# A change to a kernel

A Trainium2 kernel in raw Bass. Each change is traced through the code before it is run; then its result is given, and at the end why.

## The inputs

From the reference program:

~~~python
D_MODEL = 1024
BATCH = 1
SEQ = 512
DEPTH = 1
DEC_BATCH = 8
DEC_SEQ = 8
PAST_LEN = 4096
PAGE_SIZE = 128
H_M = 4
DH_M = D_MODEL // (2 * H_M)
W_M = H_M * DH_M
H_F = 8
DH_F = D_MODEL // (2 * H_F)
W_F = H_F * DH_F
D_MIX = W_M + W_F
N_IN = 4 * W_M + 2 * H_M + 3 * W_F + H_F
D_FF = -(-8 * D_MODEL // (3 * 256)) * 256
CHUNK = 128
Q_BLOCK = 128
FOX_F_BIAS = 4.0
EPS = 1e-6
kernel_name = 'hymba_mlstm_fox_decode_step'
_drawn_inputs = setup_inputs
def setup_inputs(seed: int = 0) -> dict:
    key = jax.random.key(seed)
    ks = jax.random.split(key, 24)
    n_pages = PAST_LEN // PAGE_SIZE
    n_pool = (DEC_BATCH * n_pages * 5) // 4
    nrm = lambda kk, shape, s=1.0: s * jax.random.normal(kk, shape, jnp.float32)
    return {
        'x_prompt': nrm(ks[0], (BATCH, SEQ, D_MODEL)),
        'x_sample': nrm(ks[1], (DEC_BATCH, DEC_SEQ, D_MODEL)),
        'cache_fox_k': nrm(ks[2], (DEPTH, n_pool, PAGE_SIZE, H_F, DH_F)),
        'cache_fox_v': nrm(ks[3], (DEPTH, n_pool, PAGE_SIZE, H_F, DH_F)),
        'cache_fox_logf': jax.nn.log_sigmoid(nrm(ks[4], (DEPTH, n_pool, PAGE_SIZE, H_F)) + FOX_F_BIAS),
        'page_table': jax.random.permutation(ks[5], n_pool)[: DEC_BATCH * n_pages].reshape(DEC_BATCH, n_pages).astype(jnp.int32),
        'state_mlstm_C': nrm(ks[6], (DEPTH, DEC_BATCH, H_M, DH_M, DH_M), 0.5),
        'state_mlstm_n': nrm(ks[7], (DEPTH, DEC_BATCH, H_M, DH_M), 0.5),
        'state_mlstm_m': nrm(ks[8], (DEPTH, DEC_BATCH, H_M)),
        'norm_mix_g': 1.0 + nrm(ks[9], (DEPTH, D_MODEL), 0.01),
        'w_in': nrm(ks[10], (DEPTH, D_MODEL, N_IN), D_MODEL ** -0.5),
        'b_m_igate': nrm(ks[11], (DEPTH, H_M), 0.1),
        'b_m_fgate': jnp.linspace(3.0, 6.0, H_M)[None, :] + nrm(ks[12], (DEPTH, H_M), 0.1),
        'b_f_fgate': FOX_F_BIAS + nrm(ks[13], (DEPTH, H_F), 0.1),
        'mlstm_head_g': 1.0 + nrm(ks[14], (DEPTH, W_M), 0.01),
        'w_out': nrm(ks[15], (DEPTH, D_MIX, D_MODEL), D_MIX ** -0.5),
        'norm_ffn_g': 1.0 + nrm(ks[16], (DEPTH, D_MODEL), 0.01),
        'w_gate': nrm(ks[17], (DEPTH, D_MODEL, D_FF), D_MODEL ** -0.5),
        'w_up': nrm(ks[18], (DEPTH, D_MODEL, D_FF), D_MODEL ** -0.5),
        'w_down': nrm(ks[19], (DEPTH, D_FF, D_MODEL), D_FF ** -0.5),
        'norm_final_g': 1.0 + nrm(ks[20], (D_MODEL,), 0.01),
    }
def setup_inputs(seed=0):
    import zlib
    import numpy as np
    out = dict(_drawn_inputs(seed))
    spreads = {}
    factors = {'cache_fox_logf': 3.644,
     'norm_mix_g': 2.931,
     'mlstm_head_g': 8.0,
     'norm_ffn_g': 8.0,
     'norm_final_g': 5.872}
    for name, (base, spread) in spreads.items():
        noise = np.random.default_rng([zlib.crc32(name.encode()), seed]).standard_normal(out[name].shape)
        drawn = base * np.exp(spread * noise) if base else spread * noise
        out[name] = jnp.asarray(drawn.astype(out[name].dtype))
    for name, factor in factors.items():
        out[name] = (out[name] * factor).astype(out[name].dtype)
    return out
~~~

## The kernel

This version passes the check below. Parts that the changes do not touch are left out, as marked.

~~~python
from contextlib import ExitStack
import numpy as np
import concourse.bass as bass
from concourse import mybir
F32 = mybir.dt.float32
F32R = mybir.dt.float32r
I32 = mybir.dt.int32
ALU = mybir.AluOpType
ACT = mybir.ActivationFunctionType
AX = mybir.AxisListType
P = 128
D = 1024
KT = D // P
SEQ, DB, DS = 512, 8, 8
NS = DB * DS
T = SEQ + NS
TH = T // 2
ST = SEQ // P
HM, DM = 4, 128
HF, DF = 8, 64
NJ = HF // 2
DFF = 2816
FT = DFF // P
PAGES, PAGE = 32, 128
PC = 4
NCH = PAGES // PC
CH = NCH + 1
PAST = PAGES * PAGE
EPS = 1e-6
NEG = -1e30
ROWS_F, ROWS_FF = 32, 64
GR = ROWS_FF + HF
QM, KM, VM, OM, QF, KF, VF = 0, 4, 8, 12, 16, 20, 24
NT_IN = 28
WT = KT * P
WSLOT = 2 * WT
ROUNDS = (12, 10)
U0_OUT = NT_IN
U0_FF = NT_IN + KT
H_AT, X_AT, W_AT = 0, 2 * KT * T, 3 * KT * T
PT_AT = W_AT + 6 * WT
ROWS_AT = PT_AT + NT_IN * T
ACT_AT = W_AT + 6 * WSLOT
STAGE_AT = ACT_AT + 2 * ROUNDS[0] * T
ARENA = STAGE_AT + 2 * T + 448
HALF, OTHER_HALF = range(0, PC // 2), range(PC // 2, PC)
K_AHEAD = 2
OUT_EARLY = 7
def constants():
# ... lines 50 to 55 left out
    block = np.zeros((P, DB))
    block[:NS] = s6 // DS == np.arange(DB)[None, :]
    new_mask = np.full((P, DB, NS), NEG)
    for b in range(DB):
# ... lines 60 to 83 left out
WIDE_COLS = 3 * P + NS + DB + DB * NS + 2 * P + NS + 2 * HM - 1
ROW_COLS = HM * P + HF * P + NS + 2 * T
def build(nc, A):
    ctx = ExitStack()
    with ctx:
        def sb(name, shape, dt=F32):
            return ctx.enter_context(nc.sbuf_tensor(name, shape, dt))
        def sem(name):
            return ctx.enter_context(nc.semaphore(name))
        PS = ctx.enter_context(nc.psum_tensor("PS", [P, 8, 512], F32))
# ... lines 94 to 148 left out
        at = [0]
        def take(words):
            at[0] += words
            assert at[0] <= ARENA, at[0]
            return arena[:, at[0] - words:at[0]]
        def rounded(name, words):
            at[0] += words
            assert at[0] <= ARENA, at[0]
            return nc.alloc_sbuf_tensor_at(name, [P, words], F32R, offset=base + 4 * (at[0] - words))[:, :]
        at[0] = H_AT
        h_hi = rounded("h_hi", KT * T).rearrange("p (k t) -> p k t", k=KT)
        h_lo = rounded("h_lo", KT * T).rearrange("p (k t) -> p k t", k=KT)
        at[0] = H_AT
        y = take(KT * T).rearrange("p (k t) -> p k t", k=KT)
# ... lines 163 to 165 left out
        at[0] = W_AT
        w_raw_in = [take(WT) for _ in range(2)]
        w_hi_in = [rounded(f"w_hi_in{i}", WT) for i in range(2)]
        w_lo_in = [rounded(f"w_lo_in{i}", WT) for i in range(2)]
        assert at[0] == PT_AT
        PT = take(NT_IN * T).rearrange("p (n t) -> p n t", n=NT_IN)
# ... lines 172 to 226 left out
        at[0] = W_AT
        w_raw = [take(WSLOT) for _ in range(2)]
        w_hi = [rounded(f"w_hi{i}", WSLOT) for i in range(2)]
        w_lo = [rounded(f"w_lo{i}", WSLOT) for i in range(2)]
        assert at[0] == ACT_AT
        act_hi = rounded("act_hi", ROUNDS[0] * T).rearrange("p (n t) -> p n t", n=ROUNDS[0])
        act_lo = rounded("act_lo", ROUNDS[0] * T).rearrange("p (n t) -> p n t", n=ROUNDS[0])
        stage = take(2 * T).rearrange("p (a t) -> p a t", a=2)
        bscr = nc.dram_tensor("bias_scratch", [DB, HF, PAST], F32, kind="Internal").ap()
        names = """wide_in const_in x_in0 x_in1 x_in2 x_in3 x_again small_in state_in idx_in lg_in w_in0 w_in1
# ... lines 237 to 239 left out
            gate_evac gate_step gate_act rows_ready rows_act wg_used page_step page_sum page_done
            unit_done gate_done tile_evac silu_done act_ready act_hi_done act_done wh_ready wl_ready nh_ready nhi_ready mixed sig_ready qk_scaled new_copied
            nat_done nat_out_v nat_out_s cat_done cat_evac newb_ready
            mb_done mb_evac wm_ready nq_ready vw_ready gated mg_ready me_ready ms_done mst_ready mnd_done mint_done num_out hn_ready
# ... lines 244 to 248 left out
        S = {n: sem(n) for n in names}
# ... lines 250 to 256 left out
        def pair(b):
            return PS[:, b:b + 2, 0:TH]
        def halves(ap):
            return ap.rearrange("p (a t) -> p a t", a=2)
        def stepped(ap, offset, dims):
            return bass.AP(ap.tensor, ap.offset + offset, [ap.ap[0], *dims])
        def hold_here(eng):
            eng.sem_inc(S["passed"], 1)
        def pages(eng, ring, sems, cache, b, c, part=range(PC)):
            hold_here(eng)
            slot = c % 4
            for g in part:
                pg = eng.value_load(ptab[0:1, bass.ds(b * PAGES + c * PC + g, 1)], min_val=0,
                                    max_val=A["npool"] - 1)
                dst = ring[slot][:, g]
                if cache is A["K"]:
                    dst = dst.rearrange("p j k -> p (j k)")
                eng.dma_start(dst, cache[bass.ds(pg, 1), :, :].rearrange("a p n -> p (a n)"))\
                   .then_inc(sems[slot], 16)
        blk = ctx.enter_context(nc.Block())
        @blk.sync
        def _(sp):
# ... lines 279 to 287 left out
            sp.dma_start(nst[:, :, :], A["n"]).then_inc(S["small_in"], 16)
            def stream(slots, src, n, words, u0, then=lambda: None):
                def load(i, s):
                    v = i * 2 + (u0 + s - 1)
                    if not (isinstance(i, int) and v < 1):
                        sp.wait_ge(S["wl_ready"], v)
                    a = src[i * 2 + s] if isinstance(i, int) else \
                        src[bass.ds(i * 2 + s, 1), :, :].rearrange("a p n -> p (a n)")
                    sp.dma_start(slots[s][:, 0:words], a).then_inc(w_in[s], 16)
                for s in range(2):
                    load(0, s)
                then()
                with sp.Fori(1, n // 2) as i:
                    for s in range(2):
                        load(i, s)
            stream(w_raw_in, A["win"], NT_IN, WT, 0)
            sp.wait_ge(S["unit_done"], NT_IN)
            sp.dma_start(ctm[:, :, :, :], A["C"]).then_inc(S["state_in"], 16)
            def load_keys(b, c):
                if c >= 4:
                    sp.wait_ge(S["sc_done"], b * CH + c - 3)
                elif not (isinstance(b, int) and b == 0):
                    sp.wait_ge(S["sc_done"], (b - 1) * CH + c + 5)
                pages(sp, kring, k_in, A["K"], b, c, HALF if isinstance(b, int) and b == 0 else range(PC))
            def load_bias(b, par, wait):
                if wait:
                    sp.wait_ge(S["sc_evac"], (b - 1) * CH)
                for h in range(HF):
                    src = bass.AP(bscr.tensor, b * (HF * PAST) + h * PAST, [[0, DS], [1, PAST]])
                    sp.dma_start(bias[par][h * DS:(h + 1) * DS, :], src).then_inc(bias_in[par], 16)
# ... lines 318 to 322 left out
            sp.wait_ge(S["mmix"], HM)
            load_bias(0, 0, False)
            load_bias(1, 1, False)
            sp.wait_ge(S["fo_done"], HF * ST)
            sp.wait_ge(S["fo_evac"], HF)
# ... lines 328 to 331 left out
            def batch(b, next_par):
                for c in range(NCH):
                    load_keys(b, c)
                    if c == 3 and next_par is not None:
                        load_bias(b + 1, next_par, True)
            batch(1, 0)
# ... lines 338 to 340 left out
            batch(DB - 2, 1)
            batch(DB - 1, None)
            for c in range(NCH):
                sp.wait_ge(S["pv_done"], (DB - 1) * CH + c - 3 if c >= 4 else (DB - 2) * CH + c + 5)
# ... lines 345 to 347 left out
            def x_again():
                sp.wait_ge(S["mixed"], KT)
                sp.dma_start(xT[:, :, :], A["x"]).then_inc(S["x_again"], 16)
            stream(w_raw, A["wout"], KT, WT, U0_OUT, x_again)
            u0 = U0_FF
            for r, n in enumerate(ROUNDS):
                stream(w_raw, A[f"wgu{r}"], n, 2 * WT, u0)
                stream(w_raw, A[f"wdown{r}"], KT, n * P, u0 + n)
                u0 += n + KT
            for kt in range(KT):
# ... lines 358 to 361 left out
        def _(pool):
# ... lines 363 to 366 left out
            pool.wait_ge(S["idx_in"], 16)
            def split_low(i, s, raw, hi, lo, words, u0):
                u = i * 2 + (u0 + s)
                pool.wait_ge(S["wh_ready"], u + 1)
                nc.gpsimd.tensor_tensor(lo[s][:, 0:words], raw[s][:, 0:words], hi[s][:, 0:words].bitcast(F32),
                                        ALU.subtract).then_inc(S["wl_ready"], 1)
            def split_lows(n, raw, hi, lo, words, u0, first=0):
                with pool.Fori(first, n // 2) as i:
                    for s in range(2):
                        split_low(i, s, raw, hi, lo, words, u0)
            for s in range(2):
                split_low(0, s, w_raw_in, w_hi_in, w_lo_in, WT, 0)
            pool.wait_ge(S["nh_ready"], KT)
            for half in range(2):
                nc.gpsimd.indirect_dma_start(
                    lg[:, half, :, :].rearrange("p h k -> p (h k)"), None, A["logf"],
                    bass.IndirectOffsetOnAxis(ap=pidx[:, half:half + 1], axis=0)).then_inc(S["lg_in"], 16)
            split_lows(NT_IN, w_raw_in, w_hi_in, w_lo_in, WT, 0, first=1)
            pool.wait_ge(S["page_done"], 1)
            for b in range(DB):
# ... lines 387 to 399 left out
            for h in range(HM):
                if h:
                    pool.wait_ge(S["ct_done"], 2 * h)
                p.tensor_scalar(wm[0:NS, :], block_of[0:NS, :], cat[0:NS, ST, h:h + 1], None, ALU.mult)\
                    .then_inc(S["wm_ready"], 1)
                pool.wait_ge(S["wm_ready"], h + 1)
# ... lines 406 to 422 left out
            def first_keys(c):
                if c >= 4:
                    pool.wait_ge(S["sc_done"], c - 3)
                pages(pool, kring, k_first, A["K"], 0, c, OTHER_HALF)
# ... lines 427 to 432 left out
            def queries(b, par):
                if not (isinstance(b, int) and b < 2):
                    pool.wait_ge(S["sc_done"], (b - 1) * CH)
                for p2 in range(2):
                    rows = slice(p2 * DF, p2 * DF + DF)
                    dst = stepped(qbd[rows, par, :, :], p2 * DS, [[NS + 2 * DS, NJ], [1, DS]])
                    nc.gpsimd.tensor_copy(dst, qf_new[rows, :, bass.ds(b * DS, DS)]).then_inc(S["q_ready"], 1)
# ... lines 440 to 447 left out
            def batch(b, par):
                for c in range(NCH):
                    if c >= 4:
                        pool.wait_ge(S["pv_done"], b * CH + c - 3)
                    elif not (isinstance(b, int) and b == 0):
                        pool.wait_ge(S["pv_done"], (b - 1) * CH + c + 5)
                    pages(pool, vring, v_in, A["V"], b, c, HALF if isinstance(b, int) and b == DB - 1 else range(PC))
                    if c == 2 and par is not None:
                        queries(b + 2, par)
            batch(0, 0)
            batch(1, 1)
            with pool.Fori(1, DB // 2 - 1) as i:
                batch(2 * i, 0)
                batch(2 * i + 1, 1)
            batch(DB - 2, None)
            batch(DB - 1, None)
            split_lows(KT, w_raw, w_hi, w_lo, WT, U0_OUT)
            u0 = U0_FF
            for n in ROUNDS:
                split_lows(n, w_raw, w_hi, w_lo, 2 * WT, u0)
                split_lows(KT, w_raw, w_hi, w_lo, n * P, u0 + n)
                u0 += n + KT
        @blk.scalar
        def _(act):
            a = nc.scalar
            def root(n):
                act.wait_ge(S["sq_used"], KT * (n + 1))
                a.activation(halves(rb[:, :]), pair(4), ACT.Sqrt, bias=epsc[:, 0:1], scale=1.0 / D)\
                    .then_inc(S["root_done"], 1)
            act.wait_ge(S["zeroed"], 2)
            root(0)
            def split_high(u, s, raw, hi, words, first=False):
                act.wait_ge(w_in[s], (u - s) * 8 + 16)
                if not first:
                    act.wait_ge(S["unit_done"], u - 1)
                    act.wait_ge(S["wl_ready"], u - 1)
                a.copy(hi[s][:, 0:words], raw[s][:, 0:words]).then_inc(S["wh_ready"], 1)
            def normalised(n):
                for kt in range(KT):
                    act.wait_ge(S["nh_ready"], n * KT + kt + 1)
                    a.copy(h_hi[:, kt, :], sq[:, kt % 2, :]).then_inc(S["nhi_ready"], 1)
            split_high(0, 0, w_raw_in, w_hi_in, WT, True)
            split_high(1, 1, w_raw_in, w_hi_in, WT, True)
            normalised(0)
            act.wait_ge(S["gate_step"], 1)
            a.activation(ge, gu, ACT.Exp).then_inc(S["gate_act"], 1)
            act.wait_ge(S["gate_step"], 3)
            a.activation(gu, gu, ACT.Ln).then_inc(S["gate_act"], 1)
            def projected(i, ahead):
                for t in range(4):
                    u = i * 4 + t
                    if t < ahead:
                        split_high(u + 2, t % 2, w_raw_in, w_hi_in, WT)
                    act.wait_ge(S["unit_done"], u + 1)
                    dst = PT[:, bass.ds(u, 1), :].rearrange("p a (g t) -> p (a g) t", g=2)
                    a.copy(dst, pair(2 * t)).then_inc(S["tile_evac"], 1)
# ... lines 504 to 523 left out
            def head_rows(h):
                act.wait_ge(S["mb_done"], h + 1)
                if h >= 2:
                    act.wait_ge(S["hn_ready"], h - 1)
                a.activation(halves(nmb), pair(0), ACT.Copy, scale=-1.0).then_inc(S["mb_evac"], 1)
                a.copy(wib[:, h % 2, :], PS[:, 1, TH:TH + NS]).then_inc(S["mb_evac"], 1)
            def square_head(h):
                act.wait_ge(S["hn_ready"], h + 1)
                act.wait_ge(S["num_out"], h + 1)
                a.activation(hs[:, h, :], mixT[:, h, :], ACT.Square).then_inc(S["squared"], 1)
# ... lines 534 to 564 left out
            def fox_biases(h):
                act.wait_ge(S["fb_done"], h + 1)
                if h:
                    act.wait_ge(S["f_max"], ST * h)
                a.copy(ncb, PS[:, 0, :]).then_inc(S["fb_evac"], 1)
# ... lines 570 to 594 left out
            def sample(b):
                first = isinstance(b, int) and b == 0
                for c in range(CH + 1):
                    if c < CH:
                        n = NS if c == NCH else PC * PAGE
                        if c == 0:
                            act.wait_ge(S["mx_ready"], b + 1)
                            if not first:
                                act.wait_ge(S["sum_read"], b)
                        if not (first and c < 3):
                            act.wait_ge(S["pt_done"], b * CH + c - 2)
                        a.activation(probs[0:NS, c % 3, 0:n], scores[0:NS, c * 512:c * 512 + n], ACT.Exp,
                                     bias=snm[:, 1:2], accum_out=ssum[:, c:c + 1]).then_inc(S["p_ready"], 1)
                    if c >= 1:
                        d = c - 1
                        act.wait_ge(S["pt_done"], b * CH + d + 1)
                        if not (first and d < 3):
                            act.wait_ge(S["pv_done"], b * CH + d - 2)
                        rows, g = (P, PC) if d < NCH else (NS, 1)
                        a.copy(p_t[d % 3][0:rows, 0:g, 0:NS],
                               PS[0:rows, 3 + d % 3, 0:g * NS].rearrange("p (g c) -> p g c", g=g))\
                            .then_inc(S["ph_ready"], 1)
                    if c < NCH:
                        if isinstance(b, int) and b == DB - 1:
                            act.wait_ge(v_in[c % 4], 16 * PC * 2 * b + 8 * PC * (c // 4 + 1))
                            act.wait_ge(v_last[c % 4], 8 * PC * (c // 4 + 1))
                        else:
                            act.wait_ge(v_in[c % 4], 16 * PC * (2 * b + (c // 4 + 1)))
                        if c >= 2:
                            act.wait_ge(S["pv_done"], b * CH + c - 1)
                        elif not first:
                            act.wait_ge(S["pv_done"], b * CH + c - 2)
                        for g in (0, 2):
                            a.copy(v_hi[c % 2][:, g:g + 2, :], vring[c % 4][:, g:g + 2, :])\
                                .then_inc(S["vh_ready"], 1)
            sample(0)
            with act.Fori(1, DB - 1) as b:
                sample(b)
            sample(DB - 1)
            def mixed_highs(tiles):
                for kt in tiles:
                    a.copy(h_hi[:, kt, :], mixT[:, kt, :]).then_inc(S["nhi_ready"], 1)
            def split_highs(n, words, u0, first=0):
                with act.Fori(first, n // 2) as i:
                    for s in range(2):
                        split_high(i * 2 + (u0 + s), s, w_raw, w_hi, words)
            act.wait_ge(S["sc_done"], DB * CH)
            mixed_highs(range(HM))
            act.wait_ge(S["pt_done"], DB * CH)
            for s in range(2):
                split_high(U0_OUT + s, s, w_raw, w_hi, WT)
            act.wait_ge(S["pv_done"], DB * CH)
            act.wait_ge(S["ot_evac"], 2 * DB)
            mixed_highs(range(HM, KT))
            split_highs(KT, WT, U0_OUT, first=1)
            split_high(U0_FF, 0, w_raw, w_hi, 2 * WT)
            split_high(U0_FF + 1, 1, w_raw, w_hi, 2 * WT)
            root(1)
            normalised(1)
            u0, f0 = U0_FF, 0
            for r, n in enumerate(ROUNDS):
                def hidden(i, ahead, u0=u0, f0=f0):
                    for t in range(2):
                        m = i * 2 + t
                        if ahead:
                            split_high(m + (u0 + 2), t, w_raw, w_hi, 2 * WT)
                        act.wait_ge(S["gate_done"], m + (f0 + 1))
                        if not (f0 == 0 and isinstance(i, int) and i == 0):
                            act.wait_ge(S["act_done"], m + (f0 - 1))
                        a.activation(halves(stage[:, t, :]), pair(4 * t), ACT.Silu).then_inc(S["silu_done"], 1)
                        act.wait_ge(S["act_ready"], m + (f0 + 1))
                        a.copy(act_hi[:, bass.ds(m, 1), :].rearrange("p a t -> p (a t)"), stage[:, t, :])\
                            .then_inc(S["act_hi_done"], 1)
                hidden(0, True)
                with act.Fori(1, n // 2 - 1) as i:
                    hidden(i, True)
                hidden(n // 2 - 1, False)
                split_highs(KT, n * P, u0 + n)
                u0 += n + KT
                f0 += n
                if r + 1 < len(ROUNDS):
                    split_high(u0, 0, w_raw, w_hi, 2 * WT)
                    split_high(u0 + 1, 1, w_raw, w_hi, 2 * WT)
            root(2)
        @blk.vector
        def _(dve):
            v = nc.vector
            def square(kt, u, t):
                if not (isinstance(u, int) and u < 2):
                    dve.wait_ge(S["sq_used"], u - 1)
                x_tile = xT[:, bass.ds(kt, 1), :].rearrange("p a t -> p (a t)")
                v.tensor_tensor(stage[:, t, :], x_tile, x_tile, ALU.mult).then_inc(S["sq_ready"], 1)
            def norm(n, highs):
                dve.wait_ge(S["root_done"], n + 1)
                v.reciprocal(rb, rb).then_inc(S["rinv_done"], 1)
                dve.wait_ge(S["rinv_done"], n + 1)
                def scaled(kt, out, done):
                    v.scalar_tensor_tensor(out=out, in0=xT[:, kt, :],
                                           scalar=gains[:, n * KT + kt:n * KT + kt + 1],
                                           in1=rb, op0=ALU.mult, op1=ALU.mult).then_inc(S[done], 1)
                def low_half(kt):
                    dve.wait_ge(S["nhi_ready"], highs + kt + 1)
                    v.tensor_tensor(h_lo[:, kt, :], sq[:, kt % 2, :], h_hi[:, kt, :].bitcast(F32), ALU.subtract)\
                        .then_inc(S["h_ready"], 1)
                if n == 2:
                    for kt in range(KT):
                        scaled(kt, y[:, kt, :], "y_ready")
                    return
                for kt in range(KT):
                    if kt >= 2:
                        low_half(kt - 2)
                        dve.wait_ge(S["h_ready"], n * KT + kt - 1)
                        if n == 0:
                            dve.wait_ge(S["wg_used"], kt - 1)
                    scaled(kt, sq[:, kt % 2, :], "nh_ready")
                low_half(KT - 2)
                low_half(KT - 1)
            for kt in range(KT):
                if kt % 2 == 0:
                    dve.wait_ge(x_in[kt // 2], 16)
                square(kt, kt, kt % 2)
            dve.wait_ge(S["wide_in"], 16)
            dve.wait_ge(S["const_in"], 2 * 16)
            norm(0, 0)
            st = [0]
            def step(ins):
                st[0] += 1
                ins.then_inc(S["gate_step"], 1)
                dve.wait_ge(S["gate_step"], st[0])
            dve.wait_ge(S["small_in"], 5 * 16)
            dve.wait_ge(S["wg_used"], KT)
            v.tensor_scalar(halves(gx), PS[0:GR, 6:8, 0:TH], gbias[:, 0:1], None, ALU.add)\
                .then_inc(S["gate_evac"], 1)
            dve.wait_ge(S["gate_evac"], 1)
            step(v.scalar_tensor_tensor(out=gu, in0=gx, scalar=-1.0, in1=gx, op0=ALU.mult, op1=ALU.min))
            dve.wait_ge(S["gate_act"], 1)
            step(v.tensor_scalar(gu, ge, 1.0, None, ALU.add))
            step(v.tensor_scalar(gd, gu, 1.0, None, ALU.subtract))
            dve.wait_ge(S["gate_act"], 2)
            step(v.tensor_tensor(gu, gu, ge, ALU.mult))
# ... lines 735 to 738 left out
            step(v.tensor_tensor(gu, gu, ge, ALU.add))
            step(v.tensor_scalar(gd, gx, 0.0, None, ALU.min))
            step(v.tensor_tensor(gd, gd, gu, ALU.subtract))
            v.tensor_copy(li, gx[0:HM, :])
# ... lines 743 to 756 left out
            v.tensor_tensor(dec[:, :], mst[:, :], m_last[:, :, DS - 1], ALU.subtract)
            v.tensor_scalar(nml[:, :], m_top[:, SEQ - 1:SEQ], -1.0, None, ALU.mult)
            a0_new = a0[:, SEQ:T].rearrange("p (b q) -> p b q", b=DB)
            v.tensor_tensor(a0_new, a0_new, m_last[:, :, DS - 1:DS].broadcast_to([HM, DB, DS]), ALU.subtract)
            v.tensor_copy(mout[:, 0:1], mt[:, SEQ - 1:SEQ])
            v.tensor_copy(mout[:, 1:1 + DB], mt[:, SEQ:T].rearrange("p (b q) -> p b q", b=DB)[:, :, DS - 1])
            step(v.tensor_tensor_scan(ncf[:, :], keep[:, :], lff[:, :], 0.0, ALU.mult, ALU.add))
            v.tensor_scalar(ncf[:, :], ncf[:, :], -1.0, None, ALU.mult).then_inc(S["rows_ready"], 1)
            dve.wait_ge(S["lg_in"], 32)
            for half in range(2):
# ... lines 767 to 771 left out
            dve.wait_ge(S["tile_evac"], KM + HM)
            v.tensor_scalar(PT[:, KM:KM + HM, :], PT[:, KM:KM + HM, :], DM ** -0.5, None, ALU.mult)\
                .then_inc(S["qk_scaled"], 1)
            dve.wait_ge(S["tile_evac"], QF + NJ)
            v.tensor_scalar(PT[:, QF:QF + NJ, :], PT[:, QF:QF + NJ, :], DF ** -0.5, None, ALU.mult)\
                .then_inc(S["qk_scaled"], 1)
            dve.wait_ge(S["qk_scaled"], 2)
# ... lines 779 to 795 left out
            R = ROWS_F + HM
# ... lines 797 to 808 left out
            def mstep(ins):
                mdv[0] += 1
                ins.then_inc(S["mdv"], 1)
                dve.wait_ge(S["mdv"], mdv[0])
            def weigh(h, i):
                n = h * (ST + 1) + i
                rows, w = (P, SEQ - i * P) if i < ST else (NS, NS)
                dve.wait_ge(S["me_ready"], n + 1)
                dve.wait_ge(S["ms_done"], n + 1)
                if n >= 2:
                    dve.wait_ge(S["mnd_done"], n - 1)
                v.tensor_tensor(mstt[0:rows, n % 2, 0:w], PS[0:rows, 4 + n % 2, 0:w], me[0:rows, n % 2, 0:w],
                                ALU.mult).then_inc(S["mst_ready"], 1)
            def states(h):
                v.tensor_tensor(ctm[:, h], ctm[:, h], decb[:, h, :].unsqueeze(2).broadcast_to([P, DB, P]), ALU.mult)
                mstep(v.tensor_tensor(nnew[:, h, :], nst[:, h, :], decb[:, h, :], ALU.mult))
                dve.wait_ge(S["ct_done"], 2 * h + 2)
                c2 = ctm[:, h].rearrange("p (a b) v -> p a (b v)", a=2)
                v.tensor_tensor(c2, PS[:, 2:4, :], c2, ALU.add)
                dve.wait_ge(S["ctp_out"], h + 1)
                v.tensor_tensor(nnew[:, h, :], ctp[:, h, DM + 1:], nnew[:, h, :], ALU.add)\
                    .then_inc(S["ct_out"], 1)
# ... lines 831 to 877 left out
            def fstep(ins):
                fd[0] += 1
                ins.then_inc(S["f_dve"], 1)
                dve.wait_ge(S["f_dve"], fd[0])
            for h in range(HF):
# ... lines 883 to 885 left out
                for i in range(ST):
# ... lines 887 to 892 left out
                    if i:
                        fstep(v.tensor_tensor_reduce(scp[:, i, 0:lo], PS[:, 1 + i, 0:lo], ncb[:, 0:lo], 1.0,
                                                     NEG, ALU.add, ALU.max, fmx[:, 1, i:i + 1]))
                        fstep(v.tensor_tensor(fmx[:, 0, i:i + 1], fmx[:, 0, i:i + 1], fmx[:, 1, i:i + 1], ALU.max))
                    v.tensor_scalar(fmx[:, 2, i:i + 1], fmx[:, 0, i:i + 1], -1.0, None, ALU.mult)\
                        .then_inc(S["f_max"], 1)
                for i in range(ST):
                    dve.wait_ge(S["f_exp"], h * ST + i + 1)
                    fstep(v.reciprocal(fmx[:, 4, i:i + 1], fmx[:, 3, i:i + 1]))
                    v.tensor_scalar(pp[:, i, 0:(i + 1) * P], pp[:, i, 0:(i + 1) * P], fmx[:, 4, i:i + 1], None,
                                    ALU.mult).then_inc(S["f_pn"], 1)
            dve.wait_ge(S["new_copied"], 3)
# ... lines 905 to 910 left out
            def score(b, par, c):
# ... lines 912 to 915 left out
                dve.wait_ge(S["sc_done"], b * CH + c + 1)
                if not (isinstance(b, int) and b == 0):
                    dve.wait_ge(S["p_ready"], (b - 1) * CH + c + 1)
                if c < NCH:
# ... lines 920 to 926 left out
            def low_values(b, c):
                for g in (0, 2):
                    dve.wait_ge(S["vh_ready"], b * (2 * NCH) + (2 * c + g // 2 + 2))
                    v.tensor_tensor(v_lo[c % 4][:, g:g + 2, :], vring[c % 4][:, g:g + 2, :],
                                    v_hi[c % 2][:, g:g + 2, :].bitcast(F32), ALU.subtract)\
                        .then_inc(S["vl_ready"], 1)
            def low_probs(b, c):
                rows, g = (P, PC) if c < NCH else (NS, 1)
                dve.wait_ge(S["ph_ready"], b * CH + c + 1)
                v.tensor_tensor(p_t[c % 3][0:rows, 0:g, NS:2 * NS],
                                PS[0:rows, 3 + c % 3, 0:g * NS].rearrange("p (g c) -> p g c", g=g),
                                p_t[c % 3][0:rows, 0:g, 0:NS].bitcast(F32), ALU.subtract)\
                    .then_inc(S["pl_ready"], 1)
            def sample(b, par, qk, pv, ot):
                for c in range(CH):
                    if qk:
                        score(b, par, c)
                    if pv and c >= 1:
                        low_probs(b - 1, c - 1)
                    if pv and c < NCH:
                        low_values(b - 1, c)
                    if ot and c == 2:
                        dve.wait_ge(S["ot_done"], b - 1)
                        for p2 in range(2):
                            rows = slice(p2 * DF, p2 * DF + DF)
                            src = stepped(PS[rows, 7, 0:NJ * NS], p2 * DS, [[NS + 2 * DS, NJ], [1, DS]])
                            v.tensor_copy(mixT[rows, NJ:2 * NJ, bass.ds((b - 2) * DS + SEQ, DS)], src)\
                                .then_inc(S["ot_evac"], 1)
                if qk:
                    dve.wait_ge(S["sc_evac"], (b + 1) * CH)
                    v.tensor_reduce(smx[:, NCH:CH], scores[0:NS, PAST:PAST + NS], AX.X, ALU.max)\
                        .then_inc(S["max_step"], 1)
                    dve.wait_ge(S["max_step"], b * 2 + 1)
                    v.tensor_reduce(snm[:, 0:1], smx[:, :], AX.X, ALU.max).then_inc(S["max_step"], 1)
                    dve.wait_ge(S["max_step"], b * 2 + 2)
                    v.tensor_scalar(snm[:, 1:2], snm[:, 0:1], -1.0, None, ALU.mult).then_inc(S["mx_ready"], 1)
                if pv:
                    low_probs(b - 1, NCH)
                    dve.wait_ge(S["p_ready"], b * CH)
                    v.tensor_reduce(sri[0:NS, 0:1], ssum[:, :], AX.X, ALU.add).then_inc(S["sum_read"], 1)
                    dve.wait_ge(S["sum_read"], b * 1)
                    v.reciprocal(sri[0:NS, 1:2], sri[0:NS, 0:1])
                    v.reciprocal(sri[NS:2 * NS, 1:2], sri[0:NS, 0:1]).then_inc(S["sum_ready"], 1)
                    dve.wait_ge(S["sum_ready"], b * 1)
                    dve.wait_ge(S["pv_done"], b * CH)
                    if ot:
                        dve.wait_ge(S["ot_done"], b - 1)
                    v.tensor_scalar(osb[:, :], PS[:, 6, :], sri[:, 1:2], None, ALU.mult)\
                        .then_inc(S["o_ready"], 1)
            sample(0, 0, True, False, False)
            sample(1, 1, True, True, False)
            with dve.Fori(1, DB // 2) as i:
                sample(2 * i, 0, True, True, True)
                sample(2 * i + 1, 1, True, True, True)
            sample(DB, 0, False, True, True)
            def mixed_lows(tiles):
                for kt in tiles:
                    dve.wait_ge(S["nhi_ready"], KT + kt + 1)
                    v.tensor_tensor(h_lo[:, kt, :], mixT[:, kt, :], h_hi[:, kt, :].bitcast(F32), ALU.subtract)\
                        .then_inc(S["mixed"], 1)
            mixed_lows(range(HM))
            sample(DB + 1, 0, False, False, True)
            dve.wait_ge(S["ot_evac"], 2 * DB)
            mixed_lows(range(HM, KT))
            def residual(u0, evacuated, squares=None):
                with dve.Fori(0, KT // 2) as i:
                    for t in range(2):
                        dve.wait_ge(S["unit_done"], i * 2 + (u0 + t + 1))
                        dst = xT[:, bass.ds(i * 2 + t, 1), :].rearrange("p a (g t) -> p (a g) t", g=2)
                        v.tensor_tensor(dst, pair(2 * t), dst, ALU.add).then_inc(S["tile_evac"], 1)
                        if squares is not None:
                            dve.wait_ge(S["tile_evac"], i * 2 + (evacuated + t + 1))
                            square(i * 2 + t, i * 2 + (squares * KT + t), t)
            dve.wait_ge(S["x_again"], 16)
            residual(U0_OUT, U0_OUT, squares=1)
            dve.wait_ge(S["tile_evac"], U0_FF)
            norm(1, 2 * KT)
            u0, f0 = U0_FF, 0
            for r, n in enumerate(ROUNDS):
                with dve.Fori(0, n // 2) as i:
                    for t in range(2):
                        m = i * 2 + t
                        dve.wait_ge(S["unit_done"], m + (u0 + 1))
                        dve.wait_ge(S["silu_done"], m + (f0 + 1))
                        v.tensor_tensor(halves(stage[:, t, :]), pair(4 * t + 2), halves(stage[:, t, :]), ALU.mult)\
                            .then_inc(S["act_ready"], 1)
                        dve.wait_ge(S["act_hi_done"], m + (f0 + 1))
                        v.tensor_tensor(act_lo[:, bass.ds(m, 1), :].rearrange("p a t -> p (a t)"), stage[:, t, :],
                                        act_hi[:, bass.ds(m, 1), :].rearrange("p a t -> p (a t)").bitcast(F32),
                                        ALU.subtract).then_inc(S["act_done"], 1)
                residual(u0 + n, U0_FF + r * KT, squares=2 if n == ROUNDS[-1] else None)
                u0 += n + KT
                f0 += n
            dve.wait_ge(S["tile_evac"], U0_FF + 2 * KT)
            norm(2, 3 * KT)
        @blk.tensor
        def _(pe):
            mm = nc.tensor.matmul
            def ssq(n, kt, t):
                pe.wait_ge(S["sq_ready"], kt + (n * KT + 1))
                for g in range(2):
                    last = mm(PS[:, 4 + g, 0:TH], ones, stage[:, t, g * TH:(g + 1) * TH],
                              start=(isinstance(kt, int) and kt == 0), stop=(isinstance(kt, int) and kt == KT - 1))
                last.then_inc(S["sq_used"], 1)
            def product_step(bk, hi, lo, x_hi, x_lo, kt, kts):
                for n, (w, x) in enumerate(((hi, x_hi), (hi, x_lo), (lo, x_hi))):
                    for g in range(2):
                        last = mm(PS[:, bk + g, 0:TH], w(kt), x[:, kt, g * TH:(g + 1) * TH],
                                  start=(kt == 0 and n == 0), stop=(kt == kts - 1 and n == 2))
                return last
            def product(bk, hi, lo, x_hi, x_lo, kts):
                for kt in range(kts):
                    last = product_step(bk, hi, lo, x_hi, x_lo, kt, kts)
                return last
            def weight_tile(ring, s, n, kts):
                w = ring[s][:, n * kts * P:(n + 1) * kts * P].rearrange("p (k c) -> p k c", k=kts)
                return lambda kt: w[:, kt, :]
            pe.wait_ge(S["wide_in"], 16)
# ... lines 1045 to 1048 left out
            for kt in range(KT + 2):
# ... lines 1050 to 1055 left out
                if kt >= 2:
# ... lines 1057 to 1059 left out
                    for t in range(2):
                        last = product_step(2 * t, weight_tile(w_hi_in, t, 0, KT), weight_tile(w_lo_in, t, 0, KT),
                                            h_hi, h_lo, kt - 2, KT)
                        if kt - 2 == KT - 1:
                            last.then_inc(S["unit_done"], 1)
            def projected(i, first=False):
                for t in range(2 if first else 0, 4):
                    u = i * 4 + t
                    pe.wait_ge(S["wl_ready"], u + 1)
                    if not first:
                        pe.wait_ge(S["tile_evac"], u - 3)
                    elif t == 3:
                        pe.wait_ge(S["gate_evac"], 1)
                    product(2 * t, weight_tile(w_hi_in, t % 2, 0, KT), weight_tile(w_lo_in, t % 2, 0, KT),
                            h_hi, h_lo, KT).then_inc(S["unit_done"], 1)
            projected(0, True)
            with pe.Fori(1, NT_IN // 4) as i:
# ... lines 1077 to 1091 left out
            R = ROWS_F + HM
# ... lines 1093 to 1106 left out
            def head_rows(h):
                hc = slice(h * P, (h + 1) * P)
                for g in range(2):
                    mm(PS[:, g, 0:TH], sel4[:, hc], m_top[:, g * TH:(g + 1) * TH], start=True, stop=True)
                mm(PS[:, 1, TH:TH + NS], sel4[:, hc], winter[:, :], start=True, stop=True)\
                    .then_inc(S["mb_done"], 1)
            def logits(h, i):
                n = h * (ST + 1) + i
                if n >= 2:
                    pe.wait_ge(S["mst_ready"], n - 1)
                if h and i == 0:
                    pe.wait_ge(S["ctp_out"], h)
                rows = P if i < ST else NS
                end = SEQ if i < ST else T
                mm(PS[0:rows, 4 + n % 2, 0:end - i * P], PT[:, KM + h, i * P:i * P + rows],
                   PT[:, QM + h, i * P:end], start=True, stop=True).then_inc(S["ms_done"], 1)
# ... lines 1123 to 1186 left out
            def fox_scores(h):
                rows = slice((h % 2) * DF, (h % 2) * DF + DF)
                if h:
                    pe.wait_ge(S["fb_evac"], h)
                mm(PS[:, 0, :], sel8[:, h * P:(h + 1) * P], ncf[:, 0:SEQ], start=True, stop=True)\
                    .then_inc(S["fb_done"], 1)
                for i in range(ST):
                    if h:
                        pe.wait_ge(S["f_max"], (h - 1) * ST + i + 1)
                    mm(PS[:, 1 + i, 0:(i + 1) * P], PT[rows, QF + h // 2, i * P:(i + 1) * P],
                       PT[rows, KF + h // 2, 0:(i + 1) * P], start=True, stop=True).then_inc(S["fs_done"], 1)
            def fox_outputs(h):
                def turn(j):
                    n = h * ST + j
                    if n >= 2:
                        pe.wait_ge(S["ft_evac"], n - 1)
                    for t in range(j, ST):
                        last = nc.tensor.transpose(PS[:, 5 + j % 2, t * P:(t + 1) * P], pp[:, t, j * P:(j + 1) * P],
                                                   ident)
                    last.then_inc(S["ft_done"], 1)
                def weigh_values(j):
                    pe.wait_ge(S["ft_evac"], h * ST + j + 1)
                    mm(PS[0:DF, 7, j * P:SEQ], fnat[:, j, h * DF:(h + 1) * DF], pts[:, j % 2, j * P:SEQ],
                       start=(j == 0), stop=(j == ST - 1)).then_inc(S["fo_done"], 1)
# ... lines 1211 to 1228 left out
            def keys_by_queries(b, par, c):
                if c == 0:
                    pe.wait_ge(S["q_ready"], 2 * b + 2)
                if c < NCH:
                    if isinstance(b, int) and b == 0:
                        pe.wait_ge(k_first[c % 4], 8 * PC * (c // 4 + 1))
                        pe.wait_ge(k_in[c % 4], 8 * PC * (c // 4 + 1))
                    else:
                        pe.wait_ge(k_in[c % 4], 16 * PC * (2 * b + c // 4))
                if not (isinstance(b, int) and b == 0 and c < 3):
                    pe.wait_ge(S["sc_evac"], b * CH + c - 2)
                w = PC * PAGE if c < NCH else NS
# ... lines 1241 to 1244 left out
            def turn_probs(b, c):
                pe.wait_ge(S["p_ready"], b * CH + c + 1)
                if not (isinstance(b, int) and b == 0 and c < 3):
                    pe.wait_ge(S["pl_ready"], b * CH + c - 2)
                hold_here(pe)
                for g in range(PC if c < NCH else 1):
                    w = P if c < NCH else NS
                    last = nc.tensor.transpose(PS[0:w, 3 + c % 3, g * NS:(g + 1) * NS],
                                               probs[0:NS, c % 3, g * P:g * P + w], ident[0:NS, 0:NS])
                last.then_inc(S["pt_done"], 1)
            def values(b, c):
                pe.wait_ge(S["pl_ready"], b * CH + c + 1)
                if c == 0 and not (isinstance(b, int) and b == 0):
                    pe.wait_ge(S["o_ready"], b)
                if c < NCH:
                    for g in range(PC):
                        if g % 2 == 0:
                            pe.wait_ge(S["vl_ready"], b * (2 * NCH) + (2 * c + g // 2 + 1))
                        mm(PS[:, 6, :], p_t[c % 3][:, g, :], v_hi[c % 2][:, g, :], start=(c == 0 and g == 0), stop=False)
                        last = mm(PS[:, 6, :], p_t[c % 3][:, g, :], v_lo[c % 4][:, g, :], start=False, stop=False)
                else:
                    mm(PS[:, 6, :], p_t[c % 3][0:NS, 0, :], vn_hi[0:NS, :], start=False, stop=False)
                    last = mm(PS[:, 6, :], p_t[c % 3][0:NS, 0, :], vn_lo[0:NS, :], start=False, stop=True)
                last.then_inc(S["pv_done"], 1)
            def turn_out(b):
                pe.wait_ge(S["o_ready"], b + 1)
                if not (isinstance(b, int) and b == 0):
                    pe.wait_ge(S["ot_evac"], 2 * b)
                for j in range(NJ):
                    last = mm(PS[:, 7, j * NS:(j + 1) * NS], osb[:, j * P:(j + 1) * P], fold, start=True, stop=True)
                last.then_inc(S["ot_done"], 1)
            def sample(b, par, qk, pv, ot):
                for c in range(CH + 2):
                    if qk and c < CH:
                        keys_by_queries(b, par, c)
                    if ot and c == 1:
                        turn_out(b - 2)
                    if pv and 1 <= c <= CH:
                        turn_probs(b - 1, c - 1)
                    if pv and c >= 2:
                        values(b - 1, c - 2)
            sample(0, 0, True, False, False)
            pe.wait_ge(S["vn_ready"], 1)
            pe.wait_ge(S["fo_evac"], HF)
            sample(1, 1, True, True, False)
            with pe.Fori(1, DB // 2) as i:
                sample(2 * i, 0, True, True, True)
                sample(2 * i + 1, 1, True, True, True)
            sample(DB, 0, False, True, True)
            turn_out(DB - 1)
            pe.wait_ge(S["ot_evac"], 2 * DB)
            def model_tiles(u0, evacuated, x_hi, x_lo, kts, squares=None):
                def two(i):
                    for s in range(2):
                        pe.wait_ge(S["wl_ready"], i * 2 + (u0 + s + 1))
                        pe.wait_ge(S["tile_evac"], i * 2 + (evacuated + s - 1))
                        for kt in range(kts):
                            if u0 == U0_OUT and isinstance(i, int) and s == 0:
                                pe.wait_ge(S["mixed"], kt + 1)
                            last = product_step(2 * s, weight_tile(w_hi, s, 0, kts), weight_tile(w_lo, s, 0, kts),
                                                x_hi, x_lo, kt, kts)
                        last.then_inc(S["unit_done"], 1)
                        if squares is not None and not (isinstance(i, int) and s == 0):
                            ssq(squares, i * 2 + (s - 1), 1 - s)
                two(0)
                with pe.Fori(1, KT // 2) as i:
                    two(i)
                if squares is not None:
                    ssq(squares, KT - 1, 1)
            model_tiles(U0_OUT, U0_OUT, h_hi, h_lo, KT, squares=1)
            u0, f0, down0 = U0_FF, 0, U0_FF
            for n in ROUNDS:
                def hidden(i, u0=u0, f0=f0):
                    for s in range(2):
                        first = f0 == 0 and isinstance(i, int)
                        pe.wait_ge(S["wl_ready"], i * 2 + (u0 + s + 1))
                        if not first:
                            pe.wait_ge(S["act_ready"], i * 2 + (f0 + s - 1))
                        for kt in range(KT):
                            if first and s == 0:
                                pe.wait_ge(S["h_ready"], KT + kt + 1)
                            for t in range(2):
                                last = product_step(4 * s + 2 * t, weight_tile(w_hi, s, t, KT),
                                                    weight_tile(w_lo, s, t, KT), h_hi, h_lo, kt, KT)
                                if kt == KT - 1:
                                    last.then_inc(S[("gate_done", "unit_done")[t]], 1)
                pe.wait_ge(S["tile_evac"], down0)
                hidden(0)
                with pe.Fori(1, n // 2) as i:
                    hidden(i)
                f0 += n
                pe.wait_ge(S["act_done"], f0)
                model_tiles(u0 + n, down0, act_hi, act_lo, n, squares=2 if n == ROUNDS[-1] else None)
                u0 += n + KT
                down0 += KT
def kernel(**inputs):
    import concourse.bacc as bacc
    from concourse.bass_utils import run_bass_kernel_spmd
    f = {k: np.asarray(v) for k, v in inputs.items()}
    def tiles(w):
        return w.reshape(w.shape[0] // P, P, w.shape[1]).transpose(1, 0, 2)
    def units(w, width):
        k, n = w.shape
        return w.reshape(k // P, P, n // width, width).transpose(2, 1, 0, 3).reshape(n // width, P, -1)
    w_in = f["w_in"][0]
    g0, f0 = 4 * HM * DM, 4 * HM * DM + 2 * HM
    wgate = np.zeros((D, GR), np.float32)
    wgate[:, 0:HM] = w_in[:, g0:g0 + HM]
    wgate[:, ROWS_F:ROWS_F + HM] = w_in[:, g0 + HM:g0 + 2 * HM]
    wgate[:, ROWS_FF:ROWS_FF + HF] = w_in[:, f0 + 3 * HF * DF:]
    gbias = np.zeros((GR, 1), np.float32)
    gbias[0:HM, 0] = f["b_m_igate"][0]
    gbias[ROWS_F:ROWS_F + HM, 0] = f["b_m_fgate"][0]
    gbias[ROWS_FF:, 0] = f["b_f_fgate"][0]
    cols = np.concatenate([w_in[:, :g0], w_in[:, f0:f0 + 3 * HF * DF]], axis=1)
    wide, rows = constants()
    gate_up = np.concatenate([units(f["w_gate"][0], P), units(f["w_up"][0], P)], axis=2)
    x = np.concatenate([f["x_prompt"].reshape(SEQ, D), f["x_sample"].reshape(NS, D)], axis=0)
    pool_k, pool_v, pool_f = f["cache_fox_k"][0], f["cache_fox_v"][0], f["cache_fox_logf"][0]
    npool = pool_k.shape[0]
    table = f["page_table"].reshape(-1)
    arrays = {
        "x": x.T.reshape(KT, P, T).transpose(1, 0, 2),
        "wide": wide,
        "rows": rows,
        "gains": np.concatenate([f["norm_mix_g"].reshape(KT, P), f["norm_ffn_g"].reshape(KT, P),
                                 f["norm_final_g"].reshape(KT, P), f["mlstm_head_g"].reshape(HM, P)]).T,
        "wgate": tiles(wgate),
        "gbias": gbias,
        "win": units(cols, P),
        "wout": units(f["w_out"][0], P),
        "ptab": table.reshape(1, -1),
        "pidx": table.reshape(2, P).T,
        "m": f["state_mlstm_m"][0].T,
        "n": f["state_mlstm_n"][0].transpose(2, 1, 0),
        "C": f["state_mlstm_C"][0].transpose(3, 1, 0, 2),
        "K": pool_k.reshape(npool, PAGE, NJ, 2 * DF).transpose(0, 3, 2, 1).reshape(npool, P, NJ * PAGE),
        "V": pool_v.reshape(npool, PAGE, HF * DF),
        "logf": pool_f.transpose(0, 2, 1).reshape(npool, HF * PAGE),
    }
    first = 0
    for r, n in enumerate(ROUNDS):
        arrays[f"wgu{r}"] = gate_up[first:first + n]
        arrays[f"wdown{r}"] = units(f["w_down"][0][first * P:(first + n) * P], P)
        first += n
    outs = {
        "o_y": (P, KT, T), "o_kf": (P, NJ, T), "o_vf": (P, NJ, T), "o_logf": (HF, T), "o_m": (HM, 1 + DB),
        "o_C": (P, HM, DB, DM), "o_n": (P, HM, DB), "o_Cp": (P, HM, DM + 1),
    }
    nc = bacc.Bacc("TRN2", target_bir_lowering=False, num_devices=1)
    arrays = {k: np.ascontiguousarray(a) for k, a in arrays.items()}
    A = {k: nc.dram_tensor("in_" + k, a.shape, mybir.dt.from_np(a.dtype), kind="ExternalInput").ap()
         for k, a in arrays.items()}
    for k, s in outs.items():
        A[k] = nc.dram_tensor(k, s, F32, kind="ExternalOutput").ap()
# ... lines 1400 to 1402 left out
    def tokens(a):
        a = a.transpose(2, 1, 0).reshape(T, -1)
        return a[:SEQ], a[SEQ:].reshape(DB, DS, -1)
# ... lines 1406 to 1417 left out
~~~

## The check

Each version is built for the chip and then run in the instruction-level simulator with its race detector on. The run must end, and the outputs must be finite and agree with the reference within bounds. A version can fail by a data race, a semaphore race, a deadlock, NaN or inf, wrong values, a read of memory that it has not written, or a refusal by the build. The simulator fills memory that was never written with NaN and refuses most reads of bytes that still belong to an earlier tile.

## Change 1, to the kernel above

~~~diff
--- before.py
+++ after.py
@@ -653,11 +653,10 @@
             normalised(1)
             u0, f0 = U0_FF, 0
             for r, n in enumerate(ROUNDS):
-                def hidden(i, ahead, u0=u0, f0=f0):
+                def hidden(i, words, u0=u0, f0=f0):
                     for t in range(2):
                         m = i * 2 + t
-                        if ahead:
-                            split_high(m + (u0 + 2), t, w_raw, w_hi, 2 * WT)
+                        split_high(m + (u0 + 2), t, w_raw, w_hi, words)
                         act.wait_ge(S["gate_done"], m + (f0 + 1))
                         if not (f0 == 0 and isinstance(i, int) and i == 0):
                             act.wait_ge(S["act_done"], m + (f0 - 1))
@@ -665,11 +664,11 @@
                         act.wait_ge(S["act_ready"], m + (f0 + 1))
                         a.copy(act_hi[:, bass.ds(m, 1), :].rearrange("p a t -> p (a t)"), stage[:, t, :])\
                             .then_inc(S["act_hi_done"], 1)
-                hidden(0, True)
+                hidden(0, 2 * WT)
                 with act.Fori(1, n // 2 - 1) as i:
-                    hidden(i, True)
-                hidden(n // 2 - 1, False)
-                split_highs(KT, n * P, u0 + n)
+                    hidden(i, 2 * WT)
+                hidden(n // 2 - 1, n * P)
+                split_highs(KT, n * P, u0 + n, first=1)
                 u0 += n + KT
                 f0 += n
                 if r + 1 < len(ROUNDS):
@@ -1293,14 +1292,14 @@
             sample(DB, 0, False, True, True)
             turn_out(DB - 1)
             pe.wait_ge(S["ot_evac"], 2 * DB)
-            def model_tiles(u0, evacuated, x_hi, x_lo, kts, squares=None):
+            def model_tiles(u0, evacuated, x_hi, x_lo, kts, x_ready, x_before, squares=None):
                 def two(i):
                     for s in range(2):
                         pe.wait_ge(S["wl_ready"], i * 2 + (u0 + s + 1))
                         pe.wait_ge(S["tile_evac"], i * 2 + (evacuated + s - 1))
                         for kt in range(kts):
-                            if u0 == U0_OUT and isinstance(i, int) and s == 0:
-                                pe.wait_ge(S["mixed"], kt + 1)
+                            if isinstance(i, int) and s == 0:
+                                pe.wait_ge(S[x_ready], x_before + kt + 1)
                             last = product_step(2 * s, weight_tile(w_hi, s, 0, kts), weight_tile(w_lo, s, 0, kts),
                                                 x_hi, x_lo, kt, kts)
                         last.then_inc(S["unit_done"], 1)
@@ -1311,7 +1310,7 @@
                     two(i)
                 if squares is not None:
                     ssq(squares, KT - 1, 1)
-            model_tiles(U0_OUT, U0_OUT, h_hi, h_lo, KT, squares=1)
+            model_tiles(U0_OUT, U0_OUT, h_hi, h_lo, KT, "mixed", 0, squares=1)
             u0, f0, down0 = U0_FF, 0, U0_FF
             for n in ROUNDS:
                 def hidden(i, u0=u0, f0=f0):
@@ -1332,9 +1331,9 @@
                 hidden(0)
                 with pe.Fori(1, n // 2) as i:
                     hidden(i)
+                pe.wait_ge(S["act_ready"], f0 + n - 1)
+                model_tiles(u0 + n, down0, act_hi, act_lo, n, "act_done", f0, squares=2 if n == ROUNDS[-1] else None)
                 f0 += n
-                pe.wait_ge(S["act_done"], f0)
-                model_tiles(u0 + n, down0, act_hi, act_lo, n, squares=2 if n == ROUNDS[-1] else None)
                 u0 += n + KT
                 down0 += KT
 def kernel(**inputs):
~~~

### Trace

1. The diff, hunk by hunk.
 - ACT `hidden(i, words)`: `split_high(m + (u0 + 2), t, w_raw, w_hi, words)` becomes unconditional. It touches `w_raw`, `w_hi`, `w_in`, `unit_done`, `wl_ready`, `wh_ready`.
 - ACT callers: the last trip becomes `hidden(n // 2 - 1, n * P)`, and `split_highs(KT, n * P, u0 + n, first=1)` skips its first pair.
 - PE `model_tiles`: gains `x_ready, x_before`. Every call with an int `i` and `s == 0` now waits per `kt`.
 - The output-projection call passes `"mixed", 0`.
 - PE rounds: the wait for all of `act_done` becomes `act_ready >= f0 + n - 1` plus per-`kt` waits on `act_done`. `f0 += n` moves after the call. PSUM banks 0 to 3, then 4 and 5 through `ssq`, and `act_hi`/`act_lo` are touched.

2. Count of units on ACT. `U0_FF` = 36. In round 0, n = 12. Trip i=0 gives m=0,1 and splits units 38, 39. Trip i=3 gives m=6,7 and splits 44, 45. Trip i=4 gives 46, 47. The last, i=5, gives m=10,11 and splits 48, 49 = `u0 + n`, `u0 + n + 1`. `split_highs` with first=1 then does i=1..3, units 50 to 55. Afterwards u0 = 56 and the pair 56, 57 follows. In round 1, n = 10: the last trip (i=4, m=8,9) splits 66, 67, then 68 to 73. Each unit occurs once and in order, so `wh_ready` keeps meaning "units so far", as `pool.wait_ge(S["wh_ready"], u + 1)` needs.

3. Do the slot and width fit? Unit 48 has t=0 and slot 0; unit 49 has slot 1; 66 and 67 likewise. SP loads `slots[s][:, 0:words]` with words `n * P`: 1536 in round 0 and 1280 in round 1. The split copies the same number, and Pool's `split_lows(KT, ..., n * P, u0 + n)` reads the same. Within WSLOT = 2048, nothing unwritten is read.

4. Is the raw data there? `act.wait_ge(w_in[s], (u - s) * 8 + 16)` for u=48 is 400 = 25 loads of slot 0, units 0, 2, ..., 48. For u=49, u-s is 48 and slot 1 also needs 400, which includes unit 49. SP issues load u only after `wl_ready >= u - 1`, so at most one load per slot semaphore is outstanding, and the full multiple of 16 names the landed load.

5. May `w_hi[0]` be overwritten at unit 48? Its last readers are PE unit 46 (m=10) and Pool's `split_low` of 46. The waits are `unit_done >= 47` and `wl_ready >= 47`, which are precisely those two. For 49: `unit_done >= 48` covers PE unit 47 and `wl_ready >= 48` Pool's 47. Pool's write of `w_lo[0]` for 48 comes after `wh_ready >= 49`, itself after `unit_done >= 47`. That closes both slots.

6. Can the earlier position deadlock? ACT at m=10 now waits for `unit_done >= 47` before its Silu of m=10. PE unit 46 needs `wl_ready >= 47` and `act_ready >= 9` (10 - 1), meaning Silu of m=8, already issued. SP's load of 48 needs `wl_ready >= 47`, given by Pool after `wh_ready >= 47`, which ACT supplied at trip 4. At m=11 ACT waits for `unit_done >= 48`. PE unit 47 needs `act_ready >= 10` (m=9), available. SP's load of 49 needs `wl_ready >= 48`, also available. ACT then does Silu(11), gated by `gate_done >= 12` and `act_done >= 10`. The DVE produces that tenth `act_done` from m=9 with ACT's copy long issued. No cycle arises in round 0. In round 1 the last trip needs units 64 and 65, with `act_ready >= 20` and `21` (f0=12), from m=7 and 8; same shape.

7. PE entering the down projection: can it start before banks 0 to 3 are released? Hidden units use `4 * s + 2 * t`: m=10 gate in banks 0,1, up in 2,3; m=11 gate in 4,5, up in 6,7. `act_ready >= f0 + n - 1` = 11 means the DVE's multiply for m=10 finished. That multiply reads `pair(2)`, and it waited `silu_done >= 11`, the Silu that reads `pair(0)`. So banks 0 to 3 have no reader left. Meanwhile Silu(11) reads 4,5 and the DVE reads 6,7. The Trainium skill's PSUM page makes a collision a matter of the same bank and quadrant; these banks differ.

8. Is the operand written when a step reads it? Step kt of the first down tile waits `act_done >= f0 + kt + 1`. With f0=0 and kt=0: 1; kt=6: 7; kt=11: 12. The increment number m+1 sits on the DVE's write of `act_lo[:, m]`, after `act_hi_done >= m + f0 + 1`, which covers ACT's `act_hi[:, m]`. In round 1 the call precedes `f0 += n`, so f0 is 12: waits 13 to 22 with n=10. The values carry no off-by-one. Tile s=1 and the `Fori` trips have no such waits, but PE has by then passed kt = n-1 in its own stream.

9. Does PE holding at kt=11 block m=11? Its last wait needs Silu(11), the copy and the subtraction. ACT's split of 49 comes before that and needs `unit_done >= 48`, already given. PE's first down tile needs `wl_ready >= 49`, from ACT's split of 48 made in trip 5 at t=0. Every dependency points backward; after trip 5, unit 50 waits for `unit_done >= 49`, the first down tile.

10. `tile_evac` in `two(0)`: `down0 - 1` and `down0` (35, 36; then 43, 44), both already met by `pe.wait_ge(S["tile_evac"], down0)` ahead of `hidden(0)`. Tile i=1 waits 37 and 38, residual evacuation of banks 0,1 and 2,3. Unchanged.

11. `ssq` in round 1 writes banks 4,5. Its first call follows tile s=1 of `two(0)`, when PE has seen `act_done >= 22`, so Silu of m=9 is over. Could `square` overwrite `stage` while ACT copies from it? It comes after `unit_done` of the first down tile, itself after all of `act_done`, and the DVE awaited every `act_hi_done`.

12. Next round's reuse: the new round's write of `act_hi[:, 0]` follows `gate_done >= 13`, issued by PE after all round 0 down tiles. Matmuls complete in program order per the Trainium skill's TensorE page, so the reads are over. Banks 4 to 7 in round 1 at s=1 wait `act_ready >= 12`, the reads of m=11. The single output-projection call keeps its values, `mixed >= 0 + kt + 1`.

13. Waits removed: only the up-front `act_done`, replaced by steps 7 and 8. Each of the semaphores used has one producer engine with ordered increments, so no other increment can satisfy a wait. The added operands are ordinary slices of existing tensors. The riskiest new access is the start of the down product in banks 0,1 while m=11 is still in flight; `pe.wait_ge(S["act_ready"], f0 + n - 1)` closes it. No fault was found, and the forecast is a pass.

Verdict before the run: it passes the check (chance of passing: 95 in 100).

### Result

The version passed the check.

## Why change 1 passed

A near version failed with a data race:

~~~text
PsumBankConflict: PSUM bank conflict (core 0): PE WRITE(PS) and the earlier Activation READ(PS) both use PSUM bank 0, partitions 0-31, and nothing orders them: the earlier instruction is Activation instruction #547 and engine PE is only synchronized with Activation instructions through #546.
Prior Instruction I-8059 : ACT Activation wait:S[act_done]>=9 out=[dt.float32@arena_set+39936:[[41536, 128], [1, 576]]] in=[dt.float32@PS_set:[[4096, 128], [512, 2], [1, 288]], 0, 1, 0] func=ActivationFunctionType.Silu  update:S[silu_done]++1
[cut]
~~~

From that version to this one:

~~~diff
--- before.py
+++ after.py
@@ -1332,4 +1332,5 @@
                 with pe.Fori(1, n // 2) as i:
                     hidden(i)
+                pe.wait_ge(S["act_ready"], f0 + n - 1)
                 model_tiles(u0 + n, down0, act_hi, act_lo, n, "act_done", f0, squares=2 if n == ROUNDS[-1] else None)
                 f0 += n
~~~

The riskiest point is where PE begins the down product. That product writes banks 0 to 3, while the last hidden tiles of the round may still be in use by ACT and DVE. The old `pe.wait_ge(S["act_done"], f0)`, with `f0` already advanced, covered both operand readiness and bank release.

Before PE's first write, the per-`kt` waits `x_before + kt + 1` replace only operand readiness. At `kt` = 0 in round 0 the wait is `act_done >= 1`, met long before.

Bank release rests on `pe.wait_ge(S["act_ready"], f0 + n - 1)`, which is 11 in round 0 and 21 in round 1. The eleventh `act_ready` is DVE's multiply for m=10. It reads `pair(2)` and had waited for `silu_done >= 11`, the Silu that reads `pair(0)`. The tile still open, m=11, uses banks 4 to 7.

The near version lacks only that line. Its message names an ACT Silu waiting `act_done >= 9`, which is m=10 in round 0, reading bank 0 against a PE write. PE was synchronized only through #546, likely the split of unit 48 that `wl_ready >= 49` covers.

The deciding rule, that two engines may not touch one PSUM bank and quadrant unordered, is stated by the message. The Trainium skill's PSUM page agrees that such an overlap raises a collision error. The passing version on a chip: not run.

The trace in hindsight. The forecast was right. Step 7 decided it: `act_ready >= 11` implies the m=10 multiply and Silu are over, and m=11 stays in banks 4 to 7. Step 8 covers the operands.

Step 6 is false where it says round 1's last trip has "`act_ready >= 20` and `21` (f0=12), from m=7 and 8". PE's wait `i * 2 + (f0 + s - 1)` with i=4 gives 19 and 20, from m=6 and 7. The conclusion that no cycle forms is unaffected. Step 13 is false where it gives each semaphore used one producer engine: `tile_evac` is raised by ACT in `projected` and by the DVE in `residual`. The forecast does not depend on it, since the printed increments of `act_ready` and `act_done` are all the DVE's.

The pass settles the doubts about deadlock and weight-slot reuse in the simulator. The steps that trace the changed waits rest on printed lines.

To carry over. When one wait for a whole stage is split into per-tile operand waits, list what else the old wait protected. Here it also released PSUM banks 0 to 3 from ACT and DVE, and that needs its own wait before PE's first write.
